# A change to a kernel

A Trainium2 kernel in raw Bass. Each change is traced through the code before it is run; then its result is given, and at the end why.

## The inputs

From the reference program:

~~~python
D_MODEL = 1024
BATCH = 1
SEQ = 256
DEPTH = 2
CTX_LEN = 256
GRID_W = 64
HEAD_DIM = 64
N_HEADS = 8
N_KV_HEADS = 2
GQA = N_HEADS // N_KV_HEADS
ATTN_WIDTH = N_HEADS * HEAD_DIM
KV_WIDTH = N_KV_HEADS * HEAD_DIM
WINDOW = 128
ATTN_BLOCK = 128
ATTN_SCALE = HEAD_DIM ** -0.5
ROPE_BASE = 10000.0
CONV_WIDTH = D_MODEL // 4
GM_WIDTH = D_MODEL // 4
GM_GROUPS = 4
GM_HEAD = GM_WIDTH // GM_GROUPS
CHUNK = 128
MIX_WIDTH = ATTN_WIDTH + CONV_WIDTH + GM_WIDTH
IN_WIDTH = ATTN_WIDTH + 2 * KV_WIDTH + 3 * CONV_WIDTH + 2 * GM_WIDTH
SPLIT_POINTS = (ATTN_WIDTH,
                ATTN_WIDTH + KV_WIDTH,
                ATTN_WIDTH + 2 * KV_WIDTH,
                ATTN_WIDTH + 2 * KV_WIDTH + CONV_WIDTH,
                ATTN_WIDTH + 2 * KV_WIDTH + 2 * CONV_WIDTH,
                ATTN_WIDTH + 2 * KV_WIDTH + 3 * CONV_WIDTH,
                ATTN_WIDTH + 2 * KV_WIDTH + 3 * CONV_WIDTH + GM_WIDTH)
N_GROUPS = 4
EXP_PER_GROUP = 8
TOP_K = 2
MOE_BLOCK = 128
def setup_inputs(seed=0):
    out = dict(first_inputs(seed))
    for name, value in second_inputs(seed + 1).items():
        if name != "x":
            out[name + "_2"] = value
    return out
def setup_inputs(seed=0):
    import zlib
    import numpy as np
    out = dict(_drawn_inputs(seed))
    spreads = {}
    factors = {'attn_sink': 8.0,
     'gm_bs': 5.396,
     'b_rg': 6.98,
     'b_re': 3.906,
     'swa_sinks_2': 8.0,
     'ssm_norm_w_2': 3.565,
     'norm_xq_w_2': 8.0,
     'norm_mem_w_2': 8.0}
    for name, (base, spread) in spreads.items():
        noise = np.random.default_rng([zlib.crc32(name.encode()), seed]).standard_normal(out[name].shape)
        drawn = base * np.exp(spread * noise) if base else spread * noise
        out[name] = __import__('jax').numpy.asarray(drawn.astype(out[name].dtype))
    for name, factor in factors.items():
        out[name] = (out[name] * factor).astype(out[name].dtype)
    return out
~~~

## The kernel

This version passes the check below. Parts that the changes do not touch are left out, as marked.

~~~python
from collections import defaultdict
from contextlib import ExitStack
import numpy as np
import concourse.bass as bass
from concourse import mybir
F32 = mybir.dt.float32
I32 = mybir.dt.int32
ALU = mybir.AluOpType
ACT = mybir.ActivationFunctionType
AX = mybir.AxisListType.X
P = 128
D = 1024
DC = D // P
DEPTH = 2
NX = 2
NH, HD, NKV = 8, 64, 2
# ... lines 17 to 19 left out
ALPHA = (2 * DEPTH) ** 0.25
EPS = 1e-6
# ... lines 22 to 24 left out
TILE = DC * 512
UNROLL = 4
OVERFLOW = tuple((2 * n - 1) // (P + 1) for n in (4 * P, 2 * P))
SLOT_BLOCKS = (8, 4)
XS_W = SLOT_BLOCKS[0] * P + P
ADA_TILES = 12
# ... lines 31 to 82 left out
def program(nc, d, ctx):
    def sb(name, shape, dt=F32):
        return ctx.enter_context(nc.sbuf_tensor(name, shape, dt))
    def sem(name):
        return ctx.enter_context(nc.semaphore(name))
    cst = sb("cst", [P, CONST_W])
    ring = sb("ring", [P, RING, DC, 512])
    S = sb("S", [P, 4, D])
    hb = sb("hb", [P, 4, D])
    hT = sb("hT", [P, 4 * D])
    modB = sb("modB", [P, 4, D])
    lnB = sb("lnB", [P, 2, D])
    small = sb("small", [P, 1024])
    cact = sb("cact", [P, DC, 2])
# ... lines 97 to 108 left out
    ident = const("ident")
    iota = const("iota")
    class Carve:
        def __init__(self, start=0):
            self.at = start
        def __call__(self, *shape):
            n = int(np.prod(shape))
            v = scr[:, self.at:self.at + n]
            self.at += n
            assert self.at <= SCR, self.at
            if len(shape) == 2:
                v = v.rearrange("p (a b) -> p a b", a=shape[0])
            if len(shape) == 3:
                v = v.rearrange("p (a b c) -> p a b c", a=shape[0], b=shape[1])
            return v
# ... lines 124 to 126 left out
    cv = Carve()
# ... lines 128 to 131 left out
    cv = Carve(attn_end)
    ropet = cv(512)
    vA = cv(4, 128)
    guv = cv(4, 512)
    qTA = cv(4, 512)
    kTA = cv(2, 512)
    cbT = cv(2, 512)
# ... lines 139 to 141 left out
    lnS = Carve(cv.at - 2056)(2, D)
    cv = Carve()
# ... lines 144 to 147 left out
    ysb = cv(2, D)
    xs_hi = cv(5, XS_W)
    wr = cv(DC, 36)
    rb = cv(36)
    mst = cv(ADA_TILES, P)
# ... lines 153 to 179 stand in the diff
    ropeu = cv(512)
    vaB = cv(2, 128)
# ... lines 182 to 186 left out
    xsn = scr[:, cv.at - 2048:cv.at].rearrange("p (a b) -> p a b", a=2)
# ... lines 188 to 190 left out
    cv = Carve(attn_end)
# ... lines 192 to 199 left out
    zB = modB[:, 0:2, :]
    gaB = modB[:, 2, :].rearrange("p (t x) -> p t x", t=2)
# ... lines 202 to 208 stand in the diff
            self.at = 0
        def __call__(self, n):
            v = small[:, self.at:self.at + n]
            self.at += n
            assert self.at <= 1024
# ... lines 214 to 223 left out
    rstd = col(4)
# ... lines 225 to 244 left out
    nmem = col(16).rearrange("p (l c) -> p l c", l=2)
    mod_d = nc.dram_tensor("mod_scratch", (DEPTH, 2, 6 * D), F32, kind="Internal").ap()
    memT_d = nc.dram_tensor("memT_scratch", (DEPTH, P, 2048), F32, kind="Internal").ap()
    kv_d = nc.dram_tensor("kv_scratch", (DEPTH, P, TILE), F32, kind="Internal").ap()
    tok_d = nc.dram_tensor("tok_scratch", (512, D), F32, kind="Internal").ap()
    ys_d = nc.dram_tensor("ys_scratch", ((E + OVERFLOW[0]) * P, D), F32, kind="Internal").ap()
# ... lines 251 to 253 left out
    mem_rows, mem_norm, mem_out, mem_in = sem("mem_rows"), sem("mem_norm"), sem("mem_out"), sem("mem_in")
    kv_out = sem("kv_out")
    norm_in, norm_used = sem("norm_in"), sem("norm_used")
    tp_full, tp_free = sem("tp_full"), sem("tp_free")
    sc_full, sc_free = sem("sc_full"), sem("sc_free")
# ... lines 259 to 265 stand in the diff
    cols_ready, modc_ready = sem("cols_ready"), sem("modc_ready")
    mixed_out = sem("mixed_out")
# ... lines 268 to 275 left out
    dve_to_act = sem("dve_to_act")
    act_to_dve = sem("act_to_dve")
# ... lines 278 to 303 left out
    def tpb(n):
        return ps[:, 4 + n % 2, :]
    def scb(n):
        return ps[:, 6 + n % 2, :]
    SEG_A = (4 + 4 + 8 + 4 + 2 + 2, 4 + 8 + 2 + 2)
    SEG_M = 3 * E + 2
    SEG_B = IN2_TILES + OUT2_TILES + MEM_TILES
    baseA, baseM, baseB = [], [], []
# ... lines 312 to 344 left out
    def _(pe):
        T = defaultdict(int)
# ... lines 347 to 357 left out
        def tp_bank():
            if T["tp"] >= 2:
                pe.wait_ge(tp_free, T["tp"] - 1)
            T["tp"] += 1
            return tpb(T["tp"] - 1)
# ... lines 363 to 375 left out
        def turn(chunks):
# ... lines 377 to 379 left out
            last.then_inc(tp_full, 1)
        def turn_rows(t, src, n):
            for c in range(0, n, 4):
                turn([src[:, (c + i) * P:(c + i + 1) * P] for i in range(min(4, n - c))])
# ... lines 384 to 388 left out
        def attention(units, score, values, nkc, hw, fill=None):
# ... lines 390 to 393 left out
            for i, (n, h) in enumerate(units):
# ... lines 395 to 400 left out
                pe.wait_ge(tp_free, T["tp"])
# ... lines 402 to 409 left out
        def gqa_score(qT, kT, lo, hi):
            def score(n, h):
                bank = sc_bank()
                o = HD * (h % 2)
# ... lines 414 to 420 stand in the diff
            tok = nt * P
            def ada(g):
                w = tile(g)
                bank = acc_bank()
                for c in range(DC):
                    for q in range(4):
                        last = mm(bank[32 * q:32 * q + 32, 0:P], cact32[:, c, :], w[:, c, q * P:(q + 1) * P],
                                  start=(c == 0), stop=(c == DC - 1))
                last.then_inc(acc_full, 1)
                release(g)
            def turn_mod_columns():
                need("cols", cols_ready)
                turn([mst[:, j, :] for j in range(4)])
            if l == 0:
# ... lines 435 to 450 stand in the diff
                    need("h", h_ready)
                turn_rows(t, S[:, t, :], DC)
# ... lines 453 to 456 left out
            for t in range(4):
                if t + 1 < 4:
                    turn_stream(t + 1)
                    pe.wait_ge(tp_free, T["tp"] - 2)
                else:
                    pe.wait_ge(tp_free, T["tp"])
                of_rows(kv_at, t, 0, 512 if t < nt else 256)
            release(kv_at)
            for t in range(nt):
                of_rows(q_at, t, 0, 512)
# ... lines 467 to 472 stand in the diff
                    turn([hb[:, t, i * P:(i + 1) * P] for i in range(4)])
                turn([hb[:, t, 512 + i * P:512 + (i + 1) * P] for i in range(2)])
            pe.wait_ge(tp_free, T["tp"])
            products_of = ((gc_at, 256), (gc_at, 384), (cx_at, 0), (cx_at, 256), (cx_at, 128), (cx_at, 384))
            def product(k, half=None):
                at, off = products_of[k]
                w = tile(at)
                if half in (None, 0):
                    T["open"] = acc_bank()
                for c in range(DC) if half is None else range(4 * half, 4 * half + 4):
                    last = mm(T["open"][:, 0:tok], w[:, c, off:off + P], hT8[:, c, 0:tok],
                              start=(c == 0), stop=(c == DC - 1))
                if half in (None, 1):
                    last.then_inc(acc_full, 1)
                    if k in (1, 5):
                        release(at)
            def gate_rows(t):
                bank = acc_bank()
                for q in range(4):
                    last = mm(bank[:, q * 64:(q + 1) * 64], gmw[:, q, :],
                              guv[:, t, 256 + q * 64:256 + (q + 1) * 64], start=True, stop=True)
# ... lines 494 to 514 stand in the diff
                            gate_rows(t)
            attention([(n, h) for n in range(nt) for h in range(NH)],
# ... lines 517 to 519 left out
            for t in range(nt):
                need("h", h_ready)
                turn([hb[:, t, i * P:(i + 1) * P] for i in range(4)])
            need("v", v_ready)
            for t in range(nt):
                turn([hb[:, t, (6 + i) * P:(7 + i) * P] for i in range(2)])
            pe.wait_ge(tp_free, T["tp"])
# ... lines 527 to 545 left out
            def route(t):
                need("h", h_ready)
                turn_rows(t, hb[:, t, :], DC)
                pe.wait_ge(tp_free, T["tp"])
# ... lines 550 to 581 left out
            pe.wait_ge(tp_free, T["tp"])
# ... lines 583 to 613 left out
            with pe.Fori(0, E // UNROLL) as i:
                for u in range(UNROLL):
# ... lines 616 to 624 left out
                    def up(flag):
                        for k, (bank, done) in enumerate(((p, m_h1), (2 + p, m_h3))):
                            products(bank, lambda c: w[k][:, c, :], DC, 512, lambda c: xgT[:, p, c, :],
                                     flag).then_inc(done, 1)
# ... lines 629 to 690 left out
        for l in range(DEPTH):
# ... lines 692 to 696 left out
            pe.wait_ge(tp_free, T["tp"])
# ... lines 698 to 736 left out
            pe.wait_ge(tp_free, T["tp"])
# ... lines 738 to 775 left out
            pe.wait_ge(tp_free, T["tp"])
# ... lines 777 to 822 left out
            pe.wait_ge(tp_free, T["tp"])
# ... lines 824 to 831 left out
            pe.wait_ge(tp_free, T["tp"])
# ... lines 833 to 844 left out
            pe.wait_ge(tp_free, T["tp"])
# ... lines 846 to 864 left out
            pe.wait_ge(tp_free, T["tp"])
            for j in range(2):
                for t in range(NX):
# ... lines 868 to 876 stand in the diff
                sp_.wait_ge(s, v)
            return ring[:, g % RING, :, :].rearrange("p c n -> p (c n)")
        def dense(src, n, g):
            for i in range(n):
                dst = slot(g + i)
# ... lines 882 to 891 stand in the diff
                for j in range(3 * UNROLL):
                    q = j - RING
                    s = (m_h1, m_h3, m_y)[q % 3]
                    sp_.wait_ge(s, i * UNROLL + (B0 + UNROLL + q // 3 + 1))
                    sp_.dma_start(ring[:, (G0 + j) % RING, :, :].rearrange("p c n -> p (c n)"),
                                  d["moe"][l][i * (3 * UNROLL) + (3 * UNROLL + j)]).then_inc(ring_full[(G0 + j) % RING], 16)
            o = ov[l]
            sp_.wait_ge(dest_ready, l + 1)
            n_over = sp_.value_load(ovid[0:1, 8:9], min_val=0, max_val=8)
            with sp_.If(n_over > 0):
                sp_.wait_ge(m_y, B0 + E)
                for j in range(OVERFLOW[l]):
                    if j > 0:
                        sp_.wait_ge(o["y"], j)
                    e = sp_.value_load(ovid[0:1, j:j + 1], min_val=0, max_val=E - 1)
# ... lines 907 to 909 left out
                sp_.wait_ge(o["y"], OVERFLOW[l])
            dense(lambda i: d["denseB"][l][MEM_V[i]], 2, G0 + 3 * E)
        for l in range(DEPTH):
            kv_at = IN2_TILES + OUT2_TILES + 2
            dense(lambda i: d["denseB"][l][ORDER_B[i]], kv_at, baseB[l])
            at = baseB[l] + kv_at
            dst = slot(at)
            sp_.wait_ge(kv_out, 16 * 2 * DEPTH)
            sp_.dma_start(dst, kv_d[l]).then_inc(ring_full[at % RING], 16)
            dense(lambda i: d["denseB"][l][ORDER_B[kv_at + i]], SEG_B - kv_at - 1, at + 1)
        sp_.wait_ge(out_ready, 1)
        sp_.dma_start(d["out"].rearrange("(t p) n -> p t n", p=P), hb[:, 0:2, :]).then_inc(out_done, 16)
        sp_.wait_ge(out_done, 16)
    @block.gpsimd
    def _(pool):
        T = defaultdict(int)
        def load(dst, src, s):
# ... lines 927 to 941 stand in the diff
            if l > 0:
                pool.wait_ge(phase, 2 * l)
            load(snk, d["attn_sink"][l:l + 1, :].to_broadcast([P, NH]), par_in)
            load(gmb, d["gm_bs"][l], par_in)
            load(cwA.rearrange("p a b -> p (a b)"), d["conv_w"][l], par_in)
            load(gmw.rearrange("p a b -> p (a b)"), d["gm_ws"][l], par_in)
            load(wr.rearrange("p a b -> p (a b)"), d["w_route"][l], par_in)
            load(rb, d["b_route"][l:l + 1, :].to_broadcast([P, 36]), par_in)
            if l == 0:
                pool.wait_ge(modc_ready, 1)
                bias_rows(1, slice(0, 4))
                pool.wait_ge(mem_out, 32)
# ... lines 954 to 977 left out
            for t in range(nt):
                T["h2"] += 1
                pool.wait_ge(tok_ready, T["h2"])
                pool.dma_start(tok_d[t * P:(t + 1) * P, :], hb[:, t, :]).then_inc(tok_out, 16)
# ... lines 982 to 1049 left out
    def _(act):
        T = defaultdict(int)
        A = nc.scalar.activation
        def copy_turned(out, n, scale=None):
            T["tp"] += 1
            act.wait_ge(tp_full, T["tp"])
            src = tpb(T["tp"] - 1)[:, 0:n * P].rearrange("p (c x) -> p c x", c=n)
            A(out, src, ACT.Copy, scale=1.0 if scale is None else scale).then_inc(tp_free, 1)
        def for_dve(f):
            T["d2a"] += 1
            act.wait_ge(dve_to_act, T["d2a"])
            f().then_inc(act_to_dve, 1)
        def attention(units, nkc, sink, heads, serve=None):
            for i, (n, h) in enumerate(units):
# ... lines 1064 to 1066 left out
                A(sbuf_p[:, i % 2, 0:nk], sbuf_s[:, i % 2, 0:nk], ACT.Exp, bias=nm[:, n, h:h + 1],
                  accum_out=rsum[:, n, h:h + 1]).then_inc(p_ready, 1)
                if sink and i >= heads and (i - 1) % heads == 0:
                    for_dve(lambda: A(esk, esk, ACT.Exp))
# ... lines 1071 to 1073 left out
            if sink:
                for_dve(lambda: A(esk, esk, ACT.Exp))
        def leave():
            for_dve(lambda: A(mx[:, 1:2], mx[:, 1:2], ACT.Copy))
            act.wait_ge(act_to_dve, T["d2a"])
            act.sem_inc(phase, 1)
# ... lines 1080 to 1102 stand in the diff
                    T["tp"] += 1
                    act.wait_ge(tp_full, T["tp"])
                    for i in range(4):
                        last = A(hT8[:, c + i, t * P:(t + 1) * P], tpb(T["tp"] - 1)[:, i * P:(i + 1) * P], ACT.Identity,
# ... lines 1107 to 1112 stand in the diff
                copy_turned(kTA[:, :, t * P:(t + 1) * P], 2)
            if l == 0:
                act.dma_start(ys_d[E * P:, :].rearrange("(b p) n -> p b n", p=P),
                              cst[:, 0:D].unsqueeze(1).to_broadcast([P, OVERFLOW[0], D])).then_inc(ys_init, 16)
            def gelu_and_sqrt(i):
                if i == 2 - l:
                    for_dve(lambda: A(guv[:, 0:nt, :], guv[:, 0:nt, :], ACT.Gelu_apprx_tanh))
                if i == (6 if l == 0 else 2):
                    for_dve(lambda: A(rstd[:, 0:nt], rstd[:, 0:nt], ACT.Sqrt))
            attention([(n, h) for n in range(nt) for h in range(NH)], lambda n: 4 if n < NX else 2, True, NH,
# ... lines 1123 to 1127 left out
            if l == 0:
                T["tp"] += 1
            def memory_out(dst):
                act.wait_ge(sc_full, T["sc"] + 1)
# ... lines 1132 to 1138 stand in the diff
                if t == nt - 1:
                    keys_out(0)
                    keys_out(1)
                for c in (0, 4):
                    copy_turned(hT8[:, c:c + 4, t * P:(t + 1) * P], 4)
# ... lines 1144 to 1150 stand in the diff
                if k == 0:
                    for_dve(lambda: A(g4[0][:, 0:nt, :], g4[0][:, 0:nt, :], ACT.Exp))
                    for_dve(lambda: A(rt[4][:, 0:nt], rt[4][:, 0:nt], ACT.Exp))
                act.wait_ge(rows_T, 3 * (K0 + k) + 1)
                A(xs_lo[:, :, k * P:(k + 1) * P], ps[:, 4 * (k % 2), 0:384].rearrange("p (c x) -> p c x", c=3),
                  ACT.Copy).then_inc(xs_act, 1)
            act.wait_ge(xs_act, K0 + SLOT_BLOCKS[l])
            act.wait_ge(xs_dve, 2 * (K0 + SLOT_BLOCKS[l]))
            def expert_tokens(p, index, done):
                at = act.value_load(starts[0:1, index], min_val=0, max_val=SLOT_BLOCKS[l] * P)
                A(xgT[:, p, 0:3, :], xs_lo[:, :, bass.ds(at, P)], ACT.Copy)
                A(xgT[:, p, 3:8, :], xs_hi[:, :, bass.ds(at, P)], ACT.Copy).then_inc(done, 1)
            act.wait_ge(plan_ready, l + 1)
            expert_tokens(0, slice(0, 1), m_xc)
            with act.Fori(0, E // UNROLL) as i:
                for u in range(UNROLL):
# ... lines 1167 to 1169 left out
                    A(eb[:, p, :], ps[:, p, :], ACT.Silu).then_inc(m_e, 1)
                    expert_tokens(1 - p, bass.ds(i * UNROLL + u + 1, 1), m_xc)
                    act.wait_ge(m_gt, b + 1)
                    A(gT[:, p, :, :].rearrange("p (b c) x -> p b (c x)", b=2), ps[:, p:p + 3:2, 0:256],
                      ACT.Copy).then_inc(m_ge, 1)
# ... lines 1175 to 1178 left out
            with act.If(n_over > 0):
                with act.Fori(0, OVERFLOW[l]) as j:
                    expert_tokens(0, bass.ds(j + E, 1), o["rows_T"])
                    act.wait_ge(o["h13"], j + 1)
                    A(eb[:, 0, :], ps[:, 0, :], ACT.Silu).then_inc(o["silu"], 1)
                    act.wait_ge(o["gated_turned"], j + 1)
# ... lines 1185 to 1197 stand in the diff
        def softplus_exps(i):
            if i == 1:
                for_dve(lambda: A(sp[1][:, :, :], sp[1][:, :, :], ACT.Exp, scale=-1.0))
                for_dve(lambda: A(aneg, aneg, ACT.Exp))
        for l in range(DEPTH):
            for_dve(lambda: A(rstd[:, 0:NX], rstd[:, 0:NX], ACT.Sqrt))
# ... lines 1204 to 1209 left out
            attention([(n, h) for n in range(NX) for h in range(NH)], lambda n: 2, True, NH, softplus_exps)
            attention([(n, h) for n in range(NX) for h in range(NH)], lambda n: 2, False, NH)
            silu(xc[:, :, :])
            silu(modB[:, 0:2, :])
# ... lines 1214 to 1239 left out
    def _(dve):
        T = defaultdict(int)
        V = nc.vector
        def step(ins):
            T["dve"] += 1
            ins.then_inc(dve_step, 1)
            dve.wait_ge(dve_step, T["dve"])
        def go(ins):
            T["dve"] += 1
            ins.then_inc(dve_step, 1)
        def done():
            dve.wait_ge(dve_step, T["dve"])
        def tell(ins, s):
            T[s.name] += 1
            ins.then_inc(s, 1)
            dve.wait_ge(s, T[s.name])
        def tt(out, a, b, op):
            return V.tensor_tensor(out, a, b, op)
        def ts(out, a, s1, s2, op0, op1=None):
            if op1 is None:
                return V.tensor_scalar(out, a, s1, None, op0)
            return V.tensor_scalar(out, a, s1, s2, op0, op1)
# ... lines 1262 to 1269 left out
        def by_act(ins=None):
            if ins is None:
                ins = V.tensor_copy(mx[:, 1:2], mx[:, 0:1])
            ins.then_inc(dve_to_act, 1)
            T["a2d"] += 1
            dve.wait_ge(act_to_dve, T["a2d"])
        def rope(out, bank, heads, table, t, halves):
# ... lines 1277 to 1282 left out
            for f in range(halves):
                for b in range(2):
                    sl = s[:, f, b, :].unsqueeze(1).to_broadcast([P, heads, w])
                    ins = tt(tmp[:, :, f, b, :], x[:, :, f, 1 - b, :], sl, ALU.mult)
# ... lines 1287 to 1353 left out
        def ask(ins):
            ins.then_inc(dve_to_act, 1)
            T["a2d"] += 1
        def answer():
            dve.wait_ge(act_to_dve, T["a2d"])
        def rms(src, scratch):
            for t in range(NX):
                step(tt(scratch(t), src(t), src(t), ALU.mult))
                step(V.tensor_reduce(rstd[:, t:t + 1], scratch(t), AX, ALU.add))
            by_act(ts(rstd[:, 0:NX], rstd[:, 0:NX], 1.0 / D, EPS, ALU.mult, ALU.add))
            step(V.reciprocal(rstd[:, 0:NX], rstd[:, 0:NX]))
        def leave():
            by_act()
# ... lines 1367 to 1372 left out
        step(ts(ce, ce, 1.0, None, ALU.add))
        step(V.reciprocal(ce, ce))
# ... lines 1375 to 1381 stand in the diff
            def add_bias(j):
                bank = acc_job()
                read(tt(mst[:, j, :], bank[:, 0:P], mst[:, j, :], ALU.add))
            def mod_columns(k, n):
                dve.wait_ge(tp_full, n)
                src = tpb(n - 1).rearrange("p (m x) -> p x m", x=32)
                step(V.tensor_copy(modc[:, k, 0, :, :], src[:, 0:2, 0:DC]))
# ... lines 1389 to 1417 stand in the diff
                step(V.tensor_copy(vA[:, t, :], bank[:, 128:256]))
                if t < nt:
                    step(V.tensor_copy(guv[:, t, 0:256], bank[:, 256:512]))
                if t < NX:
                    step(rope(kd[:, :, 0, :], bank[:, 0:128], NKV, "ropeA", t, 2))
# ... lines 1423 to 1428 stand in the diff
                if t < NX:
                    tell(rope(q3, bank, NH, "ropeA", t, 2), qk_ready)
                else:
                    read(V.tensor_copy(hb[:, t, 0:512], bank))
                    tell(V.tensor_copy(mx[:, 1:2], mx[:, 0:1]), qk_ready)
            for t in range(nt, 4):
                tell(V.tensor_copy(mx[:, 1:2], mx[:, 0:1]), qk_ready)
# ... lines 1436 to 1441 stand in the diff
                bank = acc_job()[:, 0:nt * P]
                if k < 2:
                    read(V.tensor_copy(cbT[:, k, 0:nt * P], bank))
                elif k % 2 == 0:
                    read(V.tensor_copy(ccT[:, 0:nt * P], bank))
                else:
                    read(tt(uT[:, k // 2 - 1, 0:nseg, 1:257], bank.rearrange("p (s x) -> p s x", s=nseg),
                            ccT[:, 0:nt * P].rearrange("p (s x) -> p s x", s=nseg), ALU.mult))
            def take_rows(j):
                add_bias(j)
                if j in (5, 9, 11):
                    tell(V.tensor_copy(mx[0:1, 1:2], mx[0:1, 0:1]), rows_ready)
            def take_gates(t):
                bank = acc_job()
                for q in range(4):
                    c = slice(q * 64, (q + 1) * 64)
                    ins = stt(hb[:, t, 768 + q * 64:768 + (q + 1) * 64], bank[:, c], gmb[:, q:q + 1],
                              guv[:, t, c], ALU.add, ALU.mult)
                    read(ins) if q == 3 else step(ins)
            def convolve(m, s):
                y = hT8[:, 4 + m, s * 256:(s + 1) * 256]
                step(ts(y, uT[:, m, s, 0:256], cwA[:, m, 0:1], None, ALU.mult))
                step(stt(y, uT[:, m, s, 1:257], cwA[:, m, 1:2], y, ALU.mult, ALU.add))
                step(stt(y, uT[:, m, s, 2:258], cwA[:, m, 2:3], y, ALU.mult, ALU.add))
                step(tt(y, y, cbT[:, m, s * 256:(s + 1) * 256], ALU.mult))
            def gate_moments(ts_):
                for t in ts_:
                    step(moments(t, guv[:, t, 256:512], 256))
            def gate_norm():
                step(V.reciprocal(rstd[:, 0:nt], rstd[:, 0:nt]))
                for t in range(nt):
                    v = guv[:, t, 256:512]
                    step(ts(v, v, mv[:, t, 0:1], rstd[:, t:t + 1], ALU.subtract, ALU.mult))
                tell(V.tensor_copy(mx[:, 1:2], mx[:, 0:1]), v_ready)
            def gelu():
                ask(V.tensor_copy(mx[:, 1:2], mx[:, 0:1]))
# ... lines 1478 to 1493 stand in the diff
                    answer()
                    gate_moments((0, 1))
                if i == 6:
                    gate_moments((2, 3))
                    root()
# ... lines 1499 to 1512 stand in the diff
                if i == 2:
                    answer()
                    gate_moments((0, 1))
                    root()
# ... lines 1517 to 1524 stand in the diff
            dve.wait_ge(par_in, par_a(l))
# ... lines 1526 to 1538 stand in the diff
            dve.wait_ge(gate_in, loads(l, 1))
            for t in range(nt):
                for j in range(2):
                    c = slice(j * 512, (j + 1) * 512)
                    bank = acc_job()
                    read(tt(hb[:, t, c], bank, lnB[:, t // 2, c], ALU.mult))
                    if t == 0 and j == 0:
                        tell(V.tensor_copy(mx[:, 1:2], mx[:, 0:1]), mixed_out)
                    step(stt(S[:, t, c], S[:, t, c], ALPHA, hb[:, t, c], ALU.mult, ALU.add))
# ... lines 1548 to 1552 left out
                step(stt(hb[:, t, :], modB[:, r + 1, :], 1.0, S[:, t, :], ALU.add, ALU.mult))
# ... lines 1554 to 1610 left out
            r, q, e, x, w_, at, row = (v[:, :, 0:nt] for v in rp[0:7])
# ... lines 1612 to 1628 left out
            def gate_values():
                by_act(tt(g4[0][:, 0:nt, :], gl, bc(rt[0], NG), ALU.subtract))
                by_act(tt(rt[4][:, 0:nt], rt[3][:, 0:nt], rt[2][:, 0:nt], ALU.subtract))
                step(V.tensor_reduce(rt[5][:, 0:nt], g4[0][:, 0:nt, :], AX, ALU.add))
                step(V.reciprocal(rt[5][:, 0:nt], rt[5][:, 0:nt]))
                step(ts(rt[6][:, 0:nt], rt[4][:, 0:nt], 1.0, None, ALU.add))
                step(V.reciprocal(rt[6][:, 0:nt], rt[6][:, 0:nt]))
                step(tt(gates[:, 0, 0:nt], rt[6][:, 0:nt], rt[5][:, 0:nt], ALU.mult))
                step(tt(gates[:, 1, 0:nt], gates[:, 0, 0:nt], rt[4][:, 0:nt], ALU.mult))
            def overflow_plan():
# ... lines 1639 to 1663 left out
            def rows_of_outputs():
                of_expert(r, rkv)
                of_expert(e, io(E))
                of_expert(x, ovx.unsqueeze(1).to_broadcast([P, nt, E]))
                step(ts(q, r, float(P), None, ALU.is_ge))
                for m in (2, 3):
                    step(ts(w_, r, float(m * P), None, ALU.is_ge))
                    step(tt(q, q, w_, ALU.add))
                step(stt(r, q, -float(P), r, ALU.mult, ALU.add))
                step(tt(x, x, q, ALU.add))
                step(ts(x, x, float(E - 1), None, ALU.add))
                step(tt(x, x, e, ALU.subtract))
                step(ts(q, q, 1.0, None, ALU.min))
                step(tt(x, x, q, ALU.mult))
                step(tt(x, x, e, ALU.add))
                step(stt(w_, x, float(P), r, ALU.mult, ALU.add))
                step(ts(w_, w_, 2.0, None, ALU.mult))
                step(V.tensor_copy(dest[:, 0:nt, :, 0].rearrange("p t k -> p k t"), w_))
                of_expert(q, nar.unsqueeze(1).to_broadcast([P, nt, E]))
                step(stt(w_, q, 128.0, w_, ALU.mult, ALU.add))
                step(ts(w_, w_, 1.0, None, ALU.add))
                tell(V.tensor_copy(dest[:, 0:nt, :, 1].rearrange("p t k -> p k t"), w_), dest_ready)
            B0, K0 = blocks_before[l], slot_blocks_before[l]
# ... lines 1687 to 1707 stand in the diff
                    b = i * UNROLL + (B0 + u)
# ... lines 1709 to 1728 left out
            for t in range(nt):
# ... lines 1730 to 1735 left out
                ins = stt(S[:, t, :], S[:, t, :], ALPHA, y0, ALU.mult, ALU.add)
# ... lines 1737 to 1746 left out
            dve.wait_ge(kv_out, 16 * (2 * l + 2))
# ... lines 1748 to 1998 left out
~~~

## The check

Each version is built for the chip and then run in the instruction-level simulator with its race detector on. The run must end, and the outputs must be finite and agree with the reference within bounds. A version can fail by a data race, a semaphore race, a deadlock, NaN or inf, wrong values, a read of memory that it has not written, or a refusal by the build. The simulator fills memory that was never written with NaN and refuses most reads of bytes that still belong to an earlier tile.

## Change 1, to the kernel above

~~~diff
--- before.py
+++ after.py
@@ -153,27 +153,29 @@
     cv = Carve()
     lg = cv(4, 36)
     em = cv(4, 32)
-    oh = cv(2, 4 * 32).rearrange("p k (t e) -> p k t e", t=4)
-    t32 = cv(2, 4 * 32).rearrange("p k (t e) -> p k t e", t=4)
     mem_ = cv(4, 32)
-    rk = cv(160)
     rs = cv(4, 32)
-    nov = cv(32)
-    wid = cv(32)
     sums = [cv(64), cv(64)]
-    ovx = cv(32)
-    startf = cv(32)
     ovs = cv(32)
-    nar = cv(32)
     ge = cv(2, 36).rearrange("p k (t e) -> p k t e", t=4)
     bo = cv(2, 32).rearrange("p k (t e) -> p k t e", t=4)
     R = cv(2, 512).rearrange("p k (t e) -> p k t e", t=4)
     ov3 = cv(8, 32)
     ov4 = cv(8, 32)
+    assert cv.at <= 3072, cv.at
+    cv = Carve(3072)
+    oh = cv(2, 4 * 32).rearrange("p k (t e) -> p k t e", t=4)
+    t32 = cv(2, 4 * 32).rearrange("p k (t e) -> p k t e", t=4)
+    rk = cv(160)
+    nov = cv(32)
+    wid = cv(32)
+    ovx = cv(32)
+    startf = cv(32)
+    nar = cv(32)
     assert cv.at <= 4096, cv.at
-    cv = Carve(4096)
-    memT = cv(DC, 256)
-    kv_new = cv(2, 2048)
+    kv_new = Carve(4096)(2, 2048)
+    memT = Carve(8192)(DC, 256)
+    kv_new = (kv_new[:, 0, :], Carve(10240)(2048))
     cv = Carve()
     yg = [cv(2, D), cv(2, D)]
     cv = Carve(attn_end)
@@ -202,7 +204,7 @@
     gbB = modB[:, 3, :].rearrange("p (t x) -> p t x", t=2)
     mixB = hb[:, :, :].rearrange("p a b -> p (a b)").rearrange("p (t x) -> p t x", t=2)
     hB = S[:, 2:4, :]
-    nmem_rows = guv[0:DEPTH * DC, 0, 0:P]
+    nmem_rows = cbT[0:DEPTH * DC, 0, 0:P]
     ydec = hB[:, 0, 0:512]
     class Cols:
         def __init__(self):
@@ -259,7 +261,8 @@
     dve_step = sem("dve_step")
     const_in = sem("const_in")
     par_in = sem("par_in")
-    bada_in = sem("bada_in")
+    c_in, x_in = sem("c_in"), sem("x_in")
+    bias_first, bias_rest = sem("bias_first"), sem("bias_rest")
     rows_out = sem("rows_out")
     gate_in, shift_in, last_in = sem("gate_in"), sem("shift_in"), sem("last_in")
     ln1_in, ln2_in = sem("ln1_in"), sem("ln2_in")
@@ -414,7 +417,7 @@
                 mm(bank[:, 0:hi(n) - lo(n)], qT[o:o + HD, h // 2, n * P:(n + 1) * P],
                    kT[o:o + HD, h // GQA, lo(n):hi(n)], start=True, stop=True).then_inc(sc_full, 1)
             return score
-        pe.wait_ge(const_in, 16 * 3)
+        pe.wait_ge(const_in, 16)
         for l in range(DEPTH):
             g = baseA[l]
             nt = 4 if l < DEPTH - 1 else NX
@@ -435,16 +438,12 @@
                 pe.wait_ge(c_ready, 1)
                 for j in range(4):
                     ada(g + j)
-                    if j == 1:
-                        pe.wait_ge(mem_norm, 1)
-                        nc.tensor.transpose(tp_bank()[:, 0:DEPTH * DC], nmem_rows,
-                                            ident[0:DEPTH * DC, 0:DEPTH * DC]).then_inc(tp_full, 1)
-                        for t in range(NX):
-                            turn_rows(t, hb[:, t, :], DC)
                 turn_mod_columns()
                 g += 4
-            kv_at, q_at, gc_at, cx_at, ada_at = g, g + 1, g + 2, g + 3, g + 4
-            next_at = ada_at + 8
+                pe.wait_ge(x_in, 32)
+            kv_at, q_at, gc_at, cx_at = g, g + 1, g + 2, g + 5
+            own_at = {4: g + 3, 5: g + 4, **{j: g + j for j in range(6, 12)}}
+            next_at = g + 12
             g = next_at + (4 if l == 0 else 0)
             def turn_stream(t):
                 if l > 0:
@@ -467,6 +466,12 @@
             release(q_at)
             for t in range(nt):
                 of_rows(gc_at, t, 0, 256)
+            if l == 0:
+                pe.wait_ge(mem_norm, 1)
+                nc.tensor.transpose(tp_bank()[:, 0:DEPTH * DC], nmem_rows,
+                                    ident[0:DEPTH * DC, 0:DEPTH * DC]).then_inc(tp_full, 1)
+                for t in range(NX):
+                    turn_rows(t, lnB[:, t, :], DC)
             for t in range(4):
                 need("qk", qk_ready)
                 if t < nt:
@@ -494,21 +499,25 @@
                 last.then_inc(acc_full, 1)
             def fill(i):
                 if l == 0:
-                    if i < 12:
-                        product(i // 2, i % 2)
-                    elif i < 20:
-                        ada(ada_at + i - 12)
-                    elif i < 24:
-                        ada(next_at + i - 20)
-                    elif 26 <= i < 30:
-                        if i == 26:
+                    if i < 17 and i % 3 < 2:
+                        product(i // 3, i % 3)
+                    elif i < 17:
+                        ada(own_at[4 + i // 3])
+                    elif i in (19, 21, 23):
+                        ada(own_at[9 + (i - 19) // 2])
+                    elif i in (20, 22, 24, 26):
+                        if i == 20:
                             need("v", v_ready)
-                        gate_rows(i - 26)
+                        gate_rows((i - 20) // 2)
+                    elif i in (25, 27, 29, 31):
+                        ada(next_at + (i - 25) // 2)
                 else:
-                    if i < 6:
-                        product(i)
+                    if i in (0, 1, 3, 5, 7, 9):
+                        product((i + 1) // 2)
+                    elif i < 10:
+                        ada(own_at[3 + i // 2])
                     elif i < 14:
-                        ada(ada_at + i - 6)
+                        ada(own_at[i - 2])
                     elif i == 14:
                         need("v", v_ready)
                         for t in range(nt):
@@ -868,9 +877,8 @@
                     rows(g + 3 + j, t, 512)
     @block.sync
     def _(sp_):
+        sp_.dma_start(cact[:, :, :].rearrange("p a b -> p (a b)"), d["cpack"]).then_inc(c_in, 16)
         sp_.dma_start(cst[:, :], d["consts"]).then_inc(const_in, 16)
-        sp_.dma_start(S[:, 0:2, :], d["x"].rearrange("(t p) n -> p t n", p=P)).then_inc(const_in, 16)
-        sp_.dma_start(S[:, 2:4, :], d["ctx"].rearrange("(t p) n -> p t n", p=P)).then_inc(const_in, 16)
         def slot(g):
             if g >= RING:
                 s, v = released[g - RING]
@@ -882,10 +890,19 @@
                 sp_.dma_start(dst, src(i)).then_inc(ring_full[(g + i) % RING], 16)
         for l in range(DEPTH):
             ada, own, nxt = d["denseA"][l], range(4, 12), range(4) if l == 0 else ()
-            tiles = ([ada[j] for j in nxt] + [ada[12 + k] for k in (1, 0, 2, 3)] + [ada[j] for j in own]
+            tiles = ([ada[j] for j in nxt] + [ada[k] for k in (13, 12, 14, 4, 5, 15)] + [ada[j] for j in own[2:]]
                      + [d["denseA"][1][j] for j in nxt] + [ada[16], ada[17]]
                      + [d["denseB"][l][j] for j in MEM_K])
-            dense(lambda i: tiles[i], SEG_A[l], baseA[l])
+            if l == 0:
+                dense(lambda i: tiles[i], 4, baseA[l])
+                sp_.dma_start(S[:, 0:2, :], d["x"].rearrange("(t p) n -> p t n", p=P)).then_inc(x_in, 16)
+                sp_.dma_start(S[:, 2:4, :], d["ctx"].rearrange("(t p) n -> p t n", p=P)).then_inc(x_in, 16)
+                dense(lambda i: tiles[4 + i], 2, baseA[l] + 4)
+                sp_.dma_start(lnB[:, :, :], d["mem_2"].rearrange("(t p) n -> p t n", p=P)).then_inc(mem_rows, 16)
+                sp_.dma_start(nmem_rows, d["norm_mem_w_2"].rearrange("l (c p) -> (l c) p", p=P)).then_inc(mem_rows, 16)
+                dense(lambda i: tiles[6 + i], SEG_A[l] - 6, baseA[l] + 6)
+            else:
+                dense(lambda i: tiles[i], SEG_A[l], baseA[l])
             G0, B0 = baseM[l], blocks_before[l]
             dense(lambda i: d["moe"][l][i], 3 * UNROLL, G0)
             with sp_.Fori(0, E // UNROLL - 1) as i:
@@ -927,15 +944,14 @@
             pool.dma_start(dst, src).then_inc(s, 16)
         for p in range(2):
             load(idcol[0:1, p:p + 1], d["consts"].bitcast(I32)[0:1, 0:1], m_yw[p])
-        load(hb[:, 0:2, :], d["mem_2"].rearrange("(t p) n -> p t n", p=P), mem_rows)
-        load(nmem_rows, d["norm_mem_w_2"].rearrange("l (c p) -> (l c) p", p=P), mem_rows)
         def bias_rows(l, tiles):
             bada = d["b_ada"][l:l + 1, :].rearrange("a (n j x) -> a j n x", n=ADA_TILES, j=4)
             for j in range(4):
                 load(mst[32 * j:32 * j + 32, tiles, :],
-                     bada[:, j, tiles, :].to_broadcast([32, tiles.stop - tiles.start, P]), bada_in)
-        bias_rows(0, slice(0, ADA_TILES))
-        load(cact[:, :, :].rearrange("p a b -> p (a b)"), d["cpack"], bada_in)
+                     bada[:, j, tiles, :].to_broadcast([32, tiles.stop - tiles.start, P]),
+                     bias_first if tiles.start == 0 else bias_rest)
+        bias_rows(0, slice(0, 4))
+        bias_rows(0, slice(4, ADA_TILES))
         for l in range(DEPTH):
             nt = 4 if l < DEPTH - 1 else NX
             nr = rows_of(l)
@@ -1080,23 +1096,9 @@
         for l in range(DEPTH):
             nt = 4 if l < DEPTH - 1 else NX
             if l == 0:
-                act.wait_ge(const_in, 48)
-                act.wait_ge(bada_in, 80)
+                act.wait_ge(c_in, 16)
                 A(ce, cact[:, :, :], ACT.Exp, scale=-1.0).then_inc(c_exp, 1)
-                act.wait_ge(mem_rows, 32)
-                for t in range(NX):
-                    last = A(hb[:, 2 + t, :], hb[:, t, :], ACT.Square, accum_out=rstd[:, t:t + 1])
-                last.then_inc(act_to_dve, 1)
-                for_dve(lambda: A(rstd[:, 0:NX], rstd[:, 0:NX], ACT.Sqrt))
-                T["d2a"] += 1
-                act.wait_ge(dve_to_act, T["d2a"])
-                for t in range(NX):
-                    last = A(hb[:, t, :], hb[:, t, :], ACT.Copy, scale=rstd[:, t:t + 1])
-                last.then_inc(mem_norm, 1)
-                act.wait_ge(tp_free, 5)
-                for k in range(DEPTH):
-                    act.dma_start(memT_d[k], modB[:, 2 * k:2 * k + 2, :].rearrange("p a b -> p (a b)")).then_inc(mem_out, 16)
-                T["tp"] += 6
+                T["tp"] += 1
             act.wait_ge(modc_ready, l + 1)
             for t in range(4):
                 for c in (0, 4):
@@ -1107,6 +1109,21 @@
                                  bias=modc[:, l, 0, t // 2, c + i:c + i + 1],
                                  scale=modc[:, l, 1, t // 2, c + i:c + i + 1])
                     last.then_inc(tp_free, 1)
+            if l == 0:
+                act.wait_ge(mem_rows, 32)
+                for t in range(NX):
+                    last = A(modB[:, t, :], lnB[:, t, :], ACT.Square, accum_out=rstd[:, t:t + 1])
+                last.then_inc(act_to_dve, 1)
+                for_dve(lambda: A(rstd[:, 0:NX], rstd[:, 0:NX], ACT.Sqrt))
+                T["d2a"] += 1
+                act.wait_ge(dve_to_act, T["d2a"])
+                for t in range(NX):
+                    last = A(lnB[:, t, :], lnB[:, t, :], ACT.Copy, scale=rstd[:, t:t + 1])
+                last.then_inc(mem_norm, 1)
+                T["tp"] += 5
+                act.wait_ge(tp_free, T["tp"])
+                for k in range(DEPTH):
+                    act.dma_start(memT_d[k], modB[:, 2 * k:2 * k + 2, :].rearrange("p a b -> p (a b)")).then_inc(mem_out, 16)
             for t in range(4):
                 if t < nt:
                     copy_turned(qTA[:, :, t * P:(t + 1) * P], 4, QSCALE)
@@ -1132,7 +1149,7 @@
                 A(dst, scb(T["sc"]), ACT.Copy).then_inc(sc_free, 1)
                 T["sc"] += 1
             def keys_out(k):
-                memory_out(kv_new[:, 0, k * 512:(k + 1) * 512])
+                memory_out(kv_new[0][:, k * 512:(k + 1) * 512])
             T["sc"] += attention_units[l]
             for t in range(nt):
                 for_dve(lambda: A(rstd[:, t:t + 1], rstd[:, t:t + 1], ACT.Sqrt))
@@ -1144,7 +1161,7 @@
             keys_out(2)
             keys_out(3)
             act.wait_ge(sc_free, T["sc"])
-            act.dma_start(kv_d[l][:, 0:2048], kv_new[:, 0, :]).then_inc(kv_out, 16)
+            act.dma_start(kv_d[l][:, 0:2048], kv_new[0][:, :]).then_inc(kv_out, 16)
             B0, K0 = blocks_before[l], slot_blocks_before[l]
             act.wait_ge(idx_ready, l + 1)
             for k in range(SLOT_BLOCKS[l]):
@@ -1185,13 +1202,13 @@
                     A(gT[:, 0, :, :], ps[:, 0, :].rearrange("p (c x) -> p c x", c=4),
                       ACT.Copy).then_inc(o["gated_T"], 1)
             def values_out(k):
-                memory_out(kv_new[:, 1, (k % 2) * D + k // 2 * 512:(k % 2) * D + k // 2 * 512 + 512])
+                memory_out(kv_new[1][:, (k % 2) * D + k // 2 * 512:(k % 2) * D + k // 2 * 512 + 512])
             for t in range(max(nt, 4)):
                 values_out(t)
                 if t < nt:
                     for_dve(lambda: A(rstd[:, t:t + 1], rstd[:, t:t + 1], ACT.Sqrt))
             act.wait_ge(sc_free, T["sc"])
-            act.dma_start(kv_d[l][:, 2048:4096], kv_new[:, 1, :]).then_inc(kv_out, 16)
+            act.dma_start(kv_d[l][:, 2048:4096], kv_new[1][:, :]).then_inc(kv_out, 16)
             leave()
         def silu(buf):
             for_dve(lambda: A(buf, buf, ACT.Silu))
@@ -1375,7 +1392,7 @@
         step(tt(ce, cact[:, :, :], ce, ALU.mult))
         tell(V.tensor_copy(cact32[:, :, :].rearrange("p c (r i) -> p c r i", i=2),
                            ce.unsqueeze(2).to_broadcast([P, DC, 16, 2])), c_ready)
-        dve.wait_ge(const_in, 48)
+        dve.wait_ge(const_in, 16)
         for l in range(DEPTH):
             nt = 4 if l < DEPTH - 1 else NX
             nr = rows_of(l)
@@ -1389,29 +1406,11 @@
                 tell(ts(modc[:, k, 1, :, :], src[:, 0:2, DC:2 * DC], 1.0, None, ALU.add), tp_free)
                 tell(V.tensor_copy(mx[:, 1:2], mx[:, 0:1]), modc_ready)
             if l == 0:
-                dve.wait_ge(bada_in, 16 * 5)
+                dve.wait_ge(bias_first, 16 * 4)
                 for j in range(4):
                     add_bias(j)
-                    if j != 1:
-                        continue
-                    T["a2d"] += 1
-                    dve.wait_ge(act_to_dve, T["a2d"])
-                    by_act(ts(rstd[:, 0:NX], rstd[:, 0:NX], 1.0 / D, EPS, ALU.mult, ALU.add))
-                    V.reciprocal(rstd[:, 0:NX], rstd[:, 0:NX]).then_inc(dve_to_act, 1)
-                    dve.wait_ge(tp_full, 1)
-                    tell(V.tensor_copy(nmem.rearrange("p l c -> p (l c)"), tpb(0)[:, 0:DEPTH * DC]), tp_free)
-                    for i in range(4):
-                        t, c = i // 2, 4 * (i % 2)
-                        dve.wait_ge(tp_full, i + 2)
-                        for k in range(DEPTH):
-                            wide_mem = modB[:, 2 * k:2 * k + 2, :].rearrange("p a (c t) -> p (a c) t", c=4)
-                            ins = tt(wide_mem[:, c:c + 4, t * P:(t + 1) * P],
-                                     tpb(i + 1).rearrange("p (c x) -> p c x", c=4),
-                                     nmem[:, k, c:c + 4].unsqueeze(2).to_broadcast([P, 4, P]), ALU.mult)
-                            tell(ins, tp_free) if k == 1 else go(ins)
-                    done()
                 tell(V.tensor_copy(mx[:, 1:2], mx[:, 0:1]), cols_ready)
-                mod_columns(0, 6)
+                mod_columns(0, 1)
             for t in range(4):
                 bank = acc_job()
                 kd = hb[:, t, 512:768].rearrange("p (h b x) -> p h b x", h=NKV, b=2)
@@ -1423,6 +1422,11 @@
                 else:
                     read(V.tensor_copy(kd[:, :, 0, :], bank[:, 0:128].rearrange("p (h x) -> p h x", h=NKV)))
                 step(V.tensor_copy(kd[:, :, 1, :], kd[:, :, 0, :]))
+            if l == 0:
+                T["a2d"] += 1
+                dve.wait_ge(act_to_dve, T["a2d"])
+                by_act(ts(rstd[:, 0:NX], rstd[:, 0:NX], 1.0 / D, EPS, ALU.mult, ALU.add))
+                V.reciprocal(rstd[:, 0:NX], rstd[:, 0:NX]).then_inc(dve_to_act, 1)
             for t in range(nt):
                 bank = acc_job()
                 q3 = hb[:, t, 0:512].rearrange("p (h x) -> p h x", h=NH)
@@ -1436,6 +1440,21 @@
             for t in range(nt):
                 bank = acc_job()
                 read(V.tensor_copy(guv[:, t, 256:512], bank[:, 0:256]))
+            if l == 0:
+                at = 1 + 8
+                dve.wait_ge(tp_full, at + 1)
+                tell(V.tensor_copy(nmem.rearrange("p l c -> p (l c)"), tpb(at)[:, 0:DEPTH * DC]), tp_free)
+                for i in range(4):
+                    t, c = i // 2, 4 * (i % 2)
+                    dve.wait_ge(tp_full, at + i + 2)
+                    for k in range(DEPTH):
+                        wide_mem = modB[:, 2 * k:2 * k + 2, :].rearrange("p a (c t) -> p (a c) t", c=4)
+                        ins = tt(wide_mem[:, c:c + 4, t * P:(t + 1) * P],
+                                 tpb(at + i + 1).rearrange("p (c x) -> p c x", c=4),
+                                 nmem[:, k, c:c + 4].unsqueeze(2).to_broadcast([P, 4, P]), ALU.mult)
+                        tell(ins, tp_free) if k == 1 else go(ins)
+                done()
+                dve.wait_ge(bias_rest, 16 * 4)
             nseg = nt // 2
             step(V.memset(uT[:, :, :, :], 0.0))
             def take_product(k):
@@ -1478,16 +1497,18 @@
             def root():
                 ask(ts(rstd[:, 0:nt], mv[:, 0:nt, 1], EPS, None, ALU.add))
             def beside_first(i):
-                if i in (3, 5, 7, 9, 11, 13):
-                    take_product(i // 2 - 1)
-                if 14 <= i < 22:
-                    take_rows(i - 10)
-                if i == 22:
-                    dve.wait_ge(bada_in, 16 * 9)
-                if 22 <= i < 26:
-                    add_bias(i - 22)
-                if 28 <= i:
-                    take_gates(i - 28)
+                if i < 19 and i % 3 == 0 and i > 0:
+                    take_product(i // 3 - 1)
+                if i < 19 and i % 3 == 1 and i > 1:
+                    take_rows(3 + i // 3)
+                if i in (21, 23, 25):
+                    take_rows(9 + (i - 21) // 2)
+                if i in (22, 24, 26, 28):
+                    take_gates((i - 22) // 2)
+                if i == 27:
+                    dve.wait_ge(bias_first, 16 * 8)
+                if i in (27, 29, 31):
+                    add_bias((i - 27) // 2)
                 if i == 2:
                     gelu()
                 if i == 4:
@@ -1499,14 +1520,16 @@
                 if i == 8:
                     answer()
                     gate_norm()
-                if i in (15, 17, 19, 21):
-                    convolve((i - 15) // 4, (i - 15) // 2 % 2)
+                if i in (19, 20, 30, 31):
+                    convolve(i // 30, (i - 19) % 11)
             def beside_last(i):
-                if 2 <= i < 8:
-                    take_product(i - 2)
-                if i == 8:
-                    dve.wait_ge(bada_in, 16 * 13)
-                if 8 <= i < 16:
+                if i in (2, 3, 5, 7, 9, 11):
+                    take_product((i - 1) // 2)
+                if i == 4:
+                    dve.wait_ge(bias_rest, 16 * 8)
+                if i in (4, 6, 8, 10):
+                    take_rows(2 + i // 2)
+                if 12 <= i:
                     take_rows(i - 4)
                 if i == 1:
                     gelu()
@@ -1517,8 +1540,8 @@
                 if i == 4:
                     answer()
                     gate_norm()
-                if i in (9, 11):
-                    convolve((i - 9) // 2, 0)
+                if i in (12, 13):
+                    convolve(i - 12, 0)
             def put_rows(n, hq, bank, inv):
                 tell(tt(hb[:, n, 0:512].rearrange("p (h x) -> p h x", h=NH), bank, inv, ALU.mult), av_free)
                 tell(V.tensor_copy(mx[:, 1:2], mx[:, 0:1]), h_ready)
@@ -1526,13 +1549,15 @@
             attention([(n, h) for n in range(nt) for h in range(NH)], lambda n: 512 if n < NX else 256,
                       lambda n: (const("z1", 256), const("ge", 256), None, None)[n],
                       None, True, NH, HD, put_rows, beside_first if l == 0 else beside_last)
-            if l > 0:
+            if l == 0:
+                add_bias(3)
+            else:
                 for t in range(nt):
                     take_gates(t)
             tell(V.tensor_copy(mx[:, 1:2], mx[:, 0:1]), v_ready)
             if l == 0:
                 tell(V.tensor_copy(mx[:, 1:2], mx[:, 0:1]), cols_ready)
-                mod_columns(1, 6 + 8 + (nt + 4) + NH * nt + 2 * nt + 1)
+                mod_columns(1, 1 + 8 + 5 + (nt + 4) + NH * nt + 2 * nt + 1)
             def logits(t):
                 bank = acc_job()
                 read(tt(lg[:, t, :], bank[:, 0:36], rb, ALU.add))
@@ -1687,21 +1712,18 @@
             end = SLOT_BLOCKS[l] * P
             T["sc"] += 8
             T["sc_free"] += 8
+            gate_values()
+            overflow_plan()
             dve.wait_ge(kv_out, 16 * (2 * l + 1))
             go(V.memset(xs_hi[:, :, end:end + P], 0.0))
             go(V.memset(xs_lo[:, :, end:end + P], 0.0))
             done()
             for k in range(SLOT_BLOCKS[l]):
-                if k == 0:
-                    gate_values()
-                if k == 1:
-                    overflow_plan()
-                if k == 2:
-                    rows_of_outputs()
                 for j, n in ((1, 3), (2, 2)):
                     dve.wait_ge(rows_T, 3 * (K0 + k) + j + 1)
                     V.tensor_copy(xs_hi[:, 3 * j - 3:3 * j - 3 + n, k * P:(k + 1) * P],
                                   ps[:, 4 * (k % 2) + j, 0:n * P].rearrange("p (c x) -> p c x", c=n)).then_inc(xs_dve, 1)
+            rows_of_outputs()
             with dve.Fori(0, E // UNROLL) as i:
                 for u in range(UNROLL):
                     p = u % 2
~~~

### Trace

1. Hunks in order.
   - Scratch carve: routing buffers are split into below 3072 and 3072 to 4096. `kv_new` becomes two views and `memT` moves to 8192.
   - `nmem_rows` moves from `guv` to `cbT`.
   - `bada_in` is replaced by `c_in`, `x_in`, `bias_first` and `bias_rest`.
   - PE: `const_in` 48 becomes 16. The memory transposes move after `of_rows(gc_at...)` and read `lnB`. `fill` is rescheduled.
   - SP: load order changes, and the x, ctx, mem and norm loads are now here.
   - Pool: bias rows are loaded in two parts.
   - ACT: the memory norm moves after the eight turned copies. `keys_out` and `values_out` use the new views.
   - DVE: the `nmem` copy and the `modB` products move after the gc rows, `mod_columns` counts change, and the beside schedules change.
   - DVE MoE: the three plan pieces move around the slot copies.

2. Carve sizes. Low part: 144+128+128+128+128+32+72+64+1024+256+256 = 2360, under 3072. High part: 256+256+160+5*32 = 832, ending at 3904, under 4096. `kv_new[0]` is 4096..6144, `memT` 8192..10240, `kv_new[1]` 10240..12288, all disjoint. The overlap with the omitted carve lines is not shown. Both asserts hold.

3. Bias counters. `bias_rows(0, 0:4)` gives `bias_first` 64, and layer 1's first part gives 128. DVE waits 64, then `16 * 8` at i=27. `bias_rest` reaches 64 before layer 0's row tiles, with 128 awaited at i=4 of the last layer. The old waits 80, 144 and 208 fit the old load counts. Closed.

4. Is the dropped `const_in` wait on ACT a hole, since `ys_d` is filled from `cst`? ACT first passes `act.wait_ge(modc_ready, l + 1)`, which DVE raises after `dve.wait_ge(const_in, 16)`. `S` is first read by PE after `pe.wait_ge(x_in, 32)`. `cact` is guarded by `c_in`, then by `c_exp` for DVE. Closed.

5. Fill schedule, layer 0. i=0,1 are the halves of product 0, i=2 is ada 4, and i=15,16 are product 5. DVE takes product 0 at i=3, row 4 at i=4, product 5 at 18. PE then runs ada 9 at 19, gate 0 at 20, ada 10 at 21, gate 1 at 22, ada 11 at 23, gate 2 at 24, next 0 at 25, gate 3 at 26, and next 1 to 3 at 27, 29, 31. DVE takes row 9 at 21, gate 0 at 22, row 10 at 23, gate 1 at 24, row 11 at 25, gate 2 at 26, `add_bias(0)` at 27, gate 3 at 28, `add_bias(1)` at 29, `add_bias(2)` at 31 and `add_bias(3)` afterwards. The order matches. SP's tiles 13,12,14,4,5,15 match gc at g+2, own 4 and 5 at g+3 and g+4, cx at g+5.

6. Last layer: PE runs products at 0,1,3,5,7,9, ada 4 to 7 at 2,4,6,8, then ada 8 to 11 at 10 to 13. DVE takes products at 2,3,5,7,9,11, rows 4 to 7 at 4,6,8,10, and rows 8 to 11 from i=12. The order matches.

7. Transpose-bank counts. The mod columns take turn 0, so `mod_columns(0, 1)` reads `tpb(0)` after `tp_full` 1. The stream takes turns 1 to 8. The memory transposes take 9 to 13, and `at = 9` reads `tpb(9)` at `tp_full` 10 and `tpb(10..13)` at 11 to 14. ACT goes 1, 9, then `T["tp"] += 5` to 14 and waits `tp_free` 14. `mod_columns(1, ...)` adds the same 1+8+5. No deadlock appears here.

8. What do the DVE `tell`s on `tp_free` wait for now? `tell` does `T[s.name] += 1`, `ins.then_inc(s, 1)`, `dve.wait_ge(s, T[s.name])`, and T counts only DVE's own increments. In the old code the first six `tp_free` increments were all DVE's, so the `nmem` copy waited for 1, which only its own completion could give. Now `mod_columns(0, 1)` uses count 1, then ACT adds eight through `last.then_inc(tp_free, 1)` in the stream. PE's last stream step is `pe.wait_ge(tp_free, T["tp"])` with T=9, ahead of the memory transposes. So `tp_free` is already 9 when DVE passes `tp_full` 10.

9. The first memory instruction is `tell(V.tensor_copy(nmem..., tpb(at)...), tp_free)`. T becomes 2 and the wait is `tp_free >= 2`, already met by 9. DVE therefore does not wait for the copy. Is T adjusted elsewhere, as in `T["sc_free"] += 8`? The code from `mod_columns(0, 1)` to this block is entirely printed, and no line adds to `T["tp_free"]`.

10. Does something else order the copy before its reader? The next line is `dve.wait_ge(tp_full, at + i + 2)`, value 11 for i=0. PE's turn 10 starts after `tp_bank` waits for `tp_free` T-1 = 9, which excludes the copy's increment to 10. Its rows come from `lnB`, ready at `mem_norm`. So `tp_full` 11 can arrive with the copy unfinished. The next Vector instruction, `tt(... nmem[:, k, c:c + 4] ...)` with k=0, reads `nmem[:, 0, 0:4]`, just written by the copy. The Trainium skill's VectorE page states that the pipeline drain does not make a same-engine read-after-write safe and that AWS's compiler treats one as needing a semaphore; stale reads are measured. The two accesses to `nmem` are unordered.

11. Is the useless wait also a semaphore race? The value 2 is reached by ACT's first stream increment on every schedule, and PE's wait for 9 orders all earlier increments. The wait is simply satisfied too soon. For the `modB` writes, `done()` covers the `go` instructions, and ACT's wait for 14 covers the rest.

12. MoE reorder. `gate_values` asks ACT twice, served at k == 0 before `rows_T`. `rows_of_outputs` runs after the slot copies, with `oh`, `t32`, `ovx` and `nar` kept at or above 3072. The body of `overflow_plan` is omitted. No fault is visible.

13. Forecast: the certain fault is the `nmem` copy and the multiply reading it with no effective wait, met in layer 0 before attention. The race detector should report it as a data race on SBUF. Stale values could be the effect on a chip, but the detector comes first.

Verdict before the run: it fails with a data race (chance of passing: 10 in 100).

### Result

The version failed with a data race.

~~~text
RaceCondition: Single-core race (core 0)
READ(small) without proper synchronization with prior op WRITE(small) which is DVE instruction #63, but this READ is only synchronized with DVE instructions through #62.
Prior Instruction I-8938 : DVE TensorCopy wait:S[tp_full]>=10 out=[dt.float32@small_set+896:[[1024, 128], [1, 16]]] in=[dt.float32@ps_set+2560:[[4096, 128], [1, 16]]]  update:S[tp_free]++1
Current Instruction I-8941 : DVE TensorTensor wait:S[tp_full]>=11 out=[dt.float32@modB_set:[[4096, 128], [256, 4], [1, 128]]] in=[dt.float32@ps_set+2048:[[4096, 128], [1, 512]], dt.float32@small_set+896:[[1024, 128], [1, 4], [0, 128]]] op=AluOpType.mult  update:S[dve_step]++1
~~~

## Why change 1 failed

Another version passed the same check. Against the failing version (the hunks that bear on the fault; 4 others are left out):

~~~diff
--- before.py
+++ after.py
@@ -1401,6 +1401,7 @@
                 read(tt(mst[:, j, :], bank[:, 0:P], mst[:, j, :], ALU.add))
             def mod_columns(k, n):
                 dve.wait_ge(tp_full, n)
+                T["tp_free"] = n - 1
                 src = tpb(n - 1).rearrange("p (m x) -> p x m", x=32)
                 step(V.tensor_copy(modc[:, k, 0, :, :], src[:, 0:2, 0:DC]))
                 tell(ts(modc[:, k, 1, :, :], src[:, 0:2, DC:2 * DC], 1.0, None, ALU.add), tp_free)
@@ -1441,7 +1442,7 @@
                 bank = acc_job()
                 read(V.tensor_copy(guv[:, t, 256:512], bank[:, 0:256]))
             if l == 0:
-                at = 1 + 8
+                at = T["tp_free"] = 1 + 8
                 dve.wait_ge(tp_full, at + 1)
                 tell(V.tensor_copy(nmem.rearrange("p l c -> p (l c)"), tpb(at)[:, 0:DEPTH * DC]), tp_free)
                 for i in range(4):
~~~

The cause is the DVE helper `tell`. It does `T[s.name] += 1`, then `dve.wait_ge(s, T[s.name])`, so it waits for its own completion only while `T` counts every earlier increment of `s`, those of other engines included.

The change moves the memory block behind ACT's eight stream copies, each of which does `last.then_inc(tp_free, 1)`. `mod_columns(0, 1)` leaves DVE's count at 1, and ACT takes `tp_free` to 9. PE's `pe.wait_ge(tp_free, T["tp"])` passes at 9 before the memory transposes. The `nmem` copy (I-8938) then raises DVE's count to 2, and `tp_free >= 2` already holds. I-8941 waits only for `tp_full >= 11`, which PE can give once `tp_free` is 9, and then reads `nmem`. Hence "only synchronized with DVE instructions through #62".

Before the change, only DVE had raised `tp_free` by then, so the wait for 1 meant the copy itself.

`at = T["tp_free"] = 1 + 8` makes the wait 10, which only the copy's own increment can supply: a cure. `T["tp_free"] = n - 1` corrects the same count for the later `mod_columns(1, ...)`; it does not touch this pair.

The code shows that this order is missing. The Trainium skill's VectorE page says the drain does not make a same-engine read-after-write safe and measured stale reads, so a chip could be harmed too (not run).

The trace in hindsight. The forecast was right. Steps 8 to 10 decided it: `tp_free` is 9, DVE's stale count waits for 2, and the multiply reads `nmem`. The message's `tp_full` values 10 and 11 match `at + 1` and `at + 2` with `at = 9`. Recounted: carve sums 2360 and 832, turns 1, 9 and 14, and both beside schedules hold. Step 9 says too much with "entirely printed": the bodies of `acc_job` and `read` and part of `rope` are left out, though the message bears out its conclusion. 

Step 4's `c_exp` guard on DVE, step 3's layer-1 `bias_rest` reaching 128, and step 12's `overflow_plan` rest on left-out lines. Four hunks of the passing version are not printed, so its pass does not by itself settle those doubts.

To carry over. When a block is moved past another engine's increments of a semaphore, recompute each helper wait that counts only its own engine's increments; it can be met early and order nothing.
